# A change to a kernel

A Trainium2 kernel in raw Bass. Each change is traced through the code before it is run; then its result is given, and at the end why.

## The inputs

From the reference program:

~~~python
D_MODEL = 1024
BATCH = 1
SEQ = 256
DEPTH = 2
DEC_BATCH = 8
DEC_SEQ = 1
PAST_LEN = 2048
PAGE_SIZE = 128
RWKV_HEADS = 8
RWKV_HEAD_DIM = 64
RWKV_WIDTH = RWKV_HEADS * RWKV_HEAD_DIM
DECAY_LORA = 64
ICLR_LORA = 64
GATE_LORA = 128
GN_EPS = 64e-5
MLA_HEADS = 8
QK_NOPE_DIM = 64
QK_ROPE_DIM = 32
V_HEAD_DIM = 64
MLA_WIDTH = MLA_HEADS * V_HEAD_DIM
Q_LORA = 256
KV_LORA = 128
ROPE_THETA = 10000.0
MLA_SCALE = (QK_NOPE_DIM + QK_ROPE_DIM) ** -0.5
Q_BLOCK = 128
RWKV_PROJ = 3 * RWKV_WIDTH + DECAY_LORA + ICLR_LORA + GATE_LORA
MLA_PROJ = Q_LORA + KV_LORA + QK_ROPE_DIM
IN_PROJ = RWKV_PROJ + MLA_PROJ
MIX_WIDTH = RWKV_WIDTH + MLA_WIDTH
N_MEM = 256
MEM_HEADS = 4
MEM_HEAD_DIM = D_MODEL // MEM_HEADS
D_FF = 2816
RMS_EPS = 1e-6
kernel_name = 'hymba_rwkv7_mla_macaron_step'
~~~

The reference program's inputs, by name, type and shape:

~~~text
x_prompt: float32 [1, 256, 1024]
x_sample: float32 [8, 1, 1024]
cache_ckv: float32 [2, 160, 128, 128]
cache_krope: float32 [2, 160, 128, 32]
state_wkv: float32 [2, 8, 8, 64, 64]
state_shift: float32 [2, 8, 1792]
cache_mem_k: float32 [2, 8, 256, 4, 256]
cache_mem_v: float32 [2, 8, 256, 4, 256]
page_table: int32 [8, 16]
mem_prompt: float32 [1, 256, 1024]
norm_ffn1: float32 [2, 1024]
ffn1_w_gate: float32 [2, 1024, 2816]
ffn1_w_up: float32 [2, 1024, 2816]
ffn1_w_down: float32 [2, 2816, 1024]
norm_mix: float32 [2, 1024]
w_in: float32 [2, 1024, 2208]
shift_mu: float32 [2, 1792]
rwkv_w0: float32 [2, 512]
rwkv_w_up: float32 [2, 64, 512]
rwkv_a0: float32 [2, 512]
rwkv_a_up: float32 [2, 64, 512]
rwkv_g_up: float32 [2, 128, 512]
rwkv_k_k: float32 [2, 512]
rwkv_k_a: float32 [2, 512]
rwkv_r_k: float32 [2, 8, 64]
rwkv_gn_w: float32 [2, 512]
rwkv_gn_b: float32 [2, 512]
mla_q_norm: float32 [2, 256]
mla_w_uq: float32 [2, 256, 768]
mla_kv_norm: float32 [2, 128]
mla_w_uk: float32 [2, 128, 8, 64]
mla_w_uv: float32 [2, 128, 8, 64]
w_out: float32 [2, 1024, 1024]
norm_cross: float32 [2, 1024]
norm_mem: float32 [2, 1024]
mem_w_q: float32 [2, 1024, 1024]
mem_w_k: float32 [2, 1024, 1024]
mem_w_v: float32 [2, 1024, 1024]
mem_w_o: float32 [2, 1024, 1024]
norm_ffn2: float32 [2, 1024]
ffn2_w_gate: float32 [2, 1024, 2816]
ffn2_w_up: float32 [2, 1024, 2816]
ffn2_w_down: float32 [2, 2816, 1024]
norm_final: float32 [1024]
~~~

## The kernel

This version passes the check below. Parts that the changes do not touch are left out, as marked.

~~~python
from contextlib import ExitStack
import numpy as np
import concourse.bass as bass
from concourse import mybir
ALU = mybir.AluOpType
ACT = mybir.ActivationFunctionType
AX = mybir.AxisListType
F32 = mybir.dt.float32
I32 = mybir.dt.int32
P = 128
DEPTH, D, SEQ, NS = 2, 1024, 256, 8
NT = SEQ + NS
KD = D // P
FF = 2816
KF = FF // P
H, HD = 8, 64
NJ = H // 2
RW = 14
NOPE, ROPE, CL = 64, 32, 128
QT = 2
PAST, PAGE = 2048, 128
JS = PAST // P
PER = 8
SV_STEP = 15
CHUNK = 64
LEVELS = 6
MH, MD, NM = 4, 256, 256
MLA_SCALE = (NOPE + ROPE) ** -0.5
MEM_SCALE = MD ** -0.5
RMS_EPS, GN_EPS = 1e-6, 64e-5
DECAY_C = float(np.exp(-0.5))
NEG = -1e30
VEC = {}
# ... lines 34 to 37 left out
NV = sum(t for _, t in VEC.values())
CON = {}
# ... lines 40 to 43 left out
NC_ = sum(t for _, t in CON.values())
SW = {}
# ... lines 46 to 48 left out
NSW = sum(t for _, t in SW.values())
C_IN, C_OUT, C_Q, C_MEMK, C_MEMV, C_O = 0, 9, 13, 17, 21, 25
C_BLOCKS = 29
C_SLOTS = 2
class Signal:
    def __init__(self, name, sem, total, where, unit):
        self.name, self.sem, self.unit, self.where = name, sem, unit, where
        self.base, self.per = total
        self.count = {"before": 0, "layer": 0, "after": 0}
    def by(self, instruction, times=1):
        instruction.then_inc(self.sem, self.unit)
        self.count[self.where["phase"]] += times
    def grant(self, engine):
        engine.sem_inc(self.sem, self.unit)
        self.count["before"] += 1
    def at(self, k):
        phase = self.where["phase"]
        if phase == "before":
            return self.sem, self.unit * k
        if phase == "after":
            return self.sem, self.unit * (self.base + DEPTH * self.per + k)
        return self.sem, self.where["layer"] * (self.unit * self.per) + (k + self.base) * self.unit
class Milestone:
    def __init__(self, shared, place):
        self.shared, self.place = shared, place
    def by(self, instruction):
        self.shared.by(instruction)
        self.place = self.shared.count["layer"]
    def at(self, k):
        return self.shared.at(self.place)
MILESTONES = {
# ... lines 80 to 86 left out
MILESTONE_OF = {name: shared for shared, names in MILESTONES.items() for name in names.split()}
class Chain:
    def __init__(self, engine, done):
        self.engine, self.done = engine, done
    def __call__(self, instruction, signal=None):
        signal = signal or self.done
        signal.by(instruction)
        events = 1 if isinstance(signal, Milestone) else signal.count[signal.where["phase"]]
        self.engine.wait_ge(*signal.at(events))
class Region:
    def __init__(self, tensor, start, end):
        self.tensor, self.at, self.end = tensor, start, end
    def take(self, *dims, parts=P):
        n = int(np.prod(dims))
        assert self.at + n <= self.end, (self.at, n, self.end)
        ap = self.tensor[0:parts, self.at:self.at + n]
        self.at += n
        if len(dims) > 1:
            names = "abcd"[:len(dims)]
            ap = ap.rearrange(f"p ({' '.join(names)}) -> p {' '.join(names)}",
                              **{x: d for x, d in zip(names[1:], dims[1:])})
        return ap
def build(nc, t, totals):
# ... lines 110 to 112 left out
    def signal(name):
        if name in MILESTONE_OF:
            if name not in milestones:
                milestones[name] = Milestone(signal(MILESTONE_OF[name]), totals.get(name, 1))
            return milestones[name]
        if name not in signals:
            unit = 16 if "loaded" in name or "spread" in name or name == "stored" else 1
            signals[name] = Signal(name, ctx.enter_context(nc.semaphore(name)), totals.get(name, (0, 0)), where, unit)
        return signals[name]
    def sbuf(name, shape, dtype=F32):
        return ctx.enter_context(nc.sbuf_tensor(name, shape, dtype))
    with ctx:
        ctx.enter_context(nc.allow_non_contiguous_dma("small strided pieces"))
        bank = [ctx.enter_context(nc.psum_tensor(f"bank{i}", [P, 512], F32)) for i in range(8)]
# ... lines 127 to 142 left out
        ARENA = 25140
        arena = sbuf("arena", [P, ARENA])
        vec_dram = nc.dram_tensor("sample_vectors", (6, NS, H * HD), F32, kind="Internal").ap()
        out_dram = nc.dram_tensor("sample_outputs", (NS, H * HD), F32, kind="Internal").ap()
        def c(name, *dims):
            at, n = CON[name]
            ap = con[:, at:at + n]
            return ap if not dims else ap.rearrange("p (a b) -> p a b", a=dims[0])
        def v(name, k=0):
            at, _ = VEC[name]
            return vec[:, at + k:at + k + 1]
        def sw(name, **dims):
            at, n = SW[name]
            ap = small[:, at:at + n]
            return ap.rearrange(f"p ({' '.join(dims)}) -> p {' '.join(dims)}", **dims) if dims else ap
# ... lines 158 to 164 left out
        MIX = r.at
        r = Region(arena, MIX, ARENA)
        rows1 = r.at
        ptmp = r.take(2, NT + 1)
# ... lines 169 to 192 left out
        past_kr = [r.take(JS * ROPE), r.take(JS * ROPE)]
        r = Region(arena, past2, rows0)
        past_ckv.append(r.take(JS * CL))
        past_kr.append(r.take(JS * ROPE))
        r = Region(arena, rows0, rows0 + 5 * 512)
        s_rows = [r.take(PAST)]
        s_pt = r.take(JS, H)
        s_o = r.take(2, CL)
        r = Region(arena, rows1, past2)
        s_rows.append(r.take(PAST))
        r = Region(arena, MIX, ARENA)
        AR = r.take(NJ, 2, P)
        Bt = r.take(NJ, P)
        Kt = r.take(NJ, P)
        din = r.take(NJ, P)
        tok = r.take(4, 512)
        U = r.take(H * HD)
        Z = r.take(3, NJ * P)
        dcm = r.take(NJ, P)
        wstat = r.take(NT)
        SOLVE = r.at
        MR_b = r.take(H, 2 * P)
        MR_k = r.take(H, 2 * P)
        Ml = r.take(H, P)
        X = r.take(H, P)
        XT = r.take(H, P)
        Y = r.take(H, P)
        G, Y0, WT = Ml.rearrange("p a b -> p (a b)")[:, 0:512], X.rearrange("p a b -> p (a b)")[:, 0:512], Y[:, 0:NJ, :]
        dex, dinv = X[:, 0:NJ, :], X[:, NJ:H, :]
        r = Region(ring_b[:].rearrange("p u k n -> p (u k n)"), 0, 2 * KF * P)
        logw = r.take(NJ, NT)
        cum = r.take(NJ, SEQ)
        iclr = r.take(NJ, NT)
        kk = r.take(NJ, NT)
        w1 = r.take(NJ, NT)
        svb = r.take(6, HD)
        r = Region(ring_a[:].rearrange("p u g k n -> p (u g k n)"), 0, 4 * KD * P)
        S = r.take(32, HD)
        w2 = Region(r.tensor, r.at, r.end).take(NJ, NT)
        St = r.take(32, HD)
        r = Region(sq[:].rearrange("p k n -> p (k n)"), 3 * NT, KD * NT)
        lora = r.take(NT)
        sv = r.take(NJ, 6, NS)
        sv_tok = Region(r.tensor, 0, 3 * NT).take(NJ * P)
        svv = r.take(32)
        skk = r.take(32)
        so = r.take(32)
        so_tok = r.take(NJ * P)
        r = Region(arena, SOLVE, ARENA)
        gate = r.take(NJ, NT)
        bonus = r.take(NJ, NT)
        e1 = r.take(NJ, NT)
        e2 = r.take(NJ, NT)
        mixT = hT
        r = Region(arena, 0, ARENA)
        memg = r.take(KD, NM)
        KT = r.take(KD, NM)
        V = r.take(2, D)
# ... lines 251 to 260 left out
        def mm(out, lhsT, rhs, start=True, stop=True):
            return nc.tensor.matmul(out, lhsT, rhs, start=start, stop=stop)
        def tp(out, in_, n=P):
            return nc.tensor.transpose(out, in_, ident[0:n, 0:n])
        kept = {}
        def wait_apart(engine, *waits):
            for s, value in waits:
                engine.wait_ge(s, value)
            if engine.engine in kept:
                engine.reg_alu(kept[engine.engine], kept[engine.engine], 16 * 3, ALU.bitwise_and)
        def keep_register(engine):
            kept[engine.engine] = engine.alloc_register("kept")
            engine.reg_mov(kept[engine.engine], 16 * 3)
        def use_register(engine):
            engine.wait_ge(signal("inputs_loaded").sem, engine.snap(kept[engine.engine]))
# ... lines 276 to 283 left out
            def ffn(f, layer):
                gu, down = t[f"ffn{f + 1}_gu"], t[f"ffn{f + 1}_down"]
                with sp.Fori(0, KF // 2) as i:
                    for u in range(2):
                        sp.wait_ge(*signal(f"gu_used{u}").at(f * (KF // 2) + i))
                        signal(f"gu_loaded{u}").by(
                            sp.dma_start(ring_a[:, u], gu[layer, 2 * i + u]), KF // 2)
                with sp.Fori(0, KD // 2) as i:
                    for u in range(2):
                        sp.wait_ge(*signal(f"down_used{u}").at(f * (KD // 2) + i))
                        signal(f"down_loaded{u}").by(
                            sp.dma_start(ring_b[:, u], down[layer, 2 * i + u]), KD // 2)
            def used(n):
                for first, name in ((C_O, "cross_ready"), (C_MEMV, "v_ready"), (C_MEMK, "kt_ready"),
                                    (C_Q, "mq_ready"), (C_OUT, "mix_ready"), (C_IN, "proj_ready")):
                    if n >= first:
                        return signal(name).at(2 * (n - first) + 2)
            def blocks(layer):
                for n in range(C_BLOCKS):
                    sp.wait_ge(*(used(n - C_SLOTS) if n >= C_SLOTS else signal("cross_ready").at(0)))
                    signal(f"block_loaded{n % C_SLOTS}").by(
                        sp.dma_start(ring_c[:, n % C_SLOTS], t["blocks"][layer, n]))
# ... lines 306 to 312 left out
        def _(pool):
# ... lines 314 to 320 left out
            def gather(b):
                at = bass.IndirectOffsetOnAxis(ap=rows_idx[:, b:b + 1], axis=0)
                signal(f"past_loaded{b % 3}").by(pool.indirect_dma_start(past_ckv[b % 3], None, ckv_rows, at))
                signal(f"past_loaded{b % 3}").by(pool.indirect_dma_start(past_kr[b % 3], None, kr_rows, at))
            where["phase"] = "layer"
            keep_register(pool)
            with pool.Fori(0, DEPTH) as layer:
# ... lines 328 to 345 left out
                for b in range(3, NS):
# ... lines 347 to 358 left out
                    signal("svb_loaded").by(
                        pool.dma_start(svv, vec_dram[5].rearrange("b (g v) -> (b g) v", v=32)))
                wait_apart(pool, stored.at(3))
                wait_apart(pool, signal("state_ready").at(1))
                stored.by(pool.dma_start(t["o_wkv_s"][layer], S.rearrange("p a b -> p (a b)")))
# ... lines 364 to 367 left out
                signal("so_loaded").by(pool.dma_start(so_tok[0:NS, :], out_dram))
                wait_apart(pool, stored.at(4))
                for T in range(2):
                    for n in range(1, LEVELS):
# ... lines 372 to 375 left out
                        for g in range(2):
# ... lines 377 to 379 left out
                            signal("level_ready").by(ins)
                wait_apart(pool, signal("z_out").at(4))
                stored.by(pool.dma_start(t["o_wkv"][layer], Z[:, 1, :].rearrange("p (j v) -> p j v", j=NJ)))
                wait_apart(pool, stored.at(5))
                wait_apart(pool, signal("rwkv_mixed").at(NJ))
                signal("mem_loaded").by(pool.dma_start(memg, t["mem"]))
                def load_keys(b):
                    if b >= 2:
                        wait_apart(pool, signal("mem_k_used").at(b - 1))
                    signal(f"mem_k_loaded{b % 2}").by(
                        pool.dma_start(mem_k[:, b % 2, :], t["mem_k"][layer, b].rearrange("p a b -> p (a b)")))
                def load_values(b):
                    if b >= 2:
                        wait_apart(pool, signal("mem_v_used").at(b - 1))
                    signal(f"mem_v_loaded{b % 2}").by(
                        pool.dma_start(mem_v[:, b % 2, :], t["mem_v"][layer, b].rearrange("p a b -> p (a b)")))
# ... lines 396 to 405 left out
                for b in range(2, NS):
                    load_values(b)
                wait_apart(pool, stored.at(7))
            use_register(pool)
            where["phase"] = "after"
            wait_apart(pool, signal("final_ready").at(1))
            stored.by(pool.dma_start(t["y"], hT[:]))
            wait_apart(pool, stored.at(1))
        @block.tensor
        def _(pe):
            def sum_squares(into=6, memory=False):
                signal("sumsq_ready").by(mm(bank[into][:, 0:NT], ones[:], mem_squares if memory else squares))
            def ffn(f):
# ... lines 419 to 442 left out
            def block_of(n):
                pe.wait_ge(*signal(f"block_loaded{n % C_SLOTS}").at(n // C_SLOTS + 1))
                return ring_c[:, n % C_SLOTS, :]
            def project(first, tile, n, rhs, ready, width=NT, h=None):
                blk = first + tile // 2
                if tile % 2 == 0:
                    block_of(blk)
                w = ring_c[:, blk % C_SLOTS, :].rearrange("p (u k n) -> p u k n", u=2, k=KD)
                for k in range(KD):
                    if h and tile == 0 and k % (KD // 2) == 0:
                        pe.wait_ge(*signal("h_ready").at(h + 2 * k // KD))
                    last = mm(bank[n][:, 0:width], w[:, tile % 2, k, :], rhs[:, k, 0:width], k == 0, k == KD - 1)
                signal(ready).by(last)
                return last
# ... lines 457 to 514 left out
                def scores(u):
                    qt, h0, nh = units[u]
                    if u >= 2:
                        pe.wait_ge(*signal("score_out").at(u - 1))
                    for i in range(nh):
                        h, n = h0 + i, (qt + 1) * P
                        out = bank[u % 2][:, i * n:i * n + n]
                        mm(out, qlat[:, h, qt * P:qt * P + P], ckv[:, 0:n], True, False)
                        last = mm(out, qr[:, h // 4, qt * P:qt * P + P], kr_group[:, h % 4, 0:n], False, True)
                    signal("score_ready").by(last)
# ... lines 525 to 547 left out
            def sample_attention():
# ... lines 549 to 565 left out
                def ckv_t_out(m):
                    return signal("ckv_t_act" if m % 2 else "ckv_t_dve").at(m // 2 + 1)
                def bank7_read(s):
                    if 0 < s <= 8:
                        pe.wait_ge(*signal("wa_out").at(s))
                    elif 8 < s <= SV_STEP:
                        pe.wait_ge(*signal("kk_norm_out").at(min(s, 12) - 8))
                    elif s > SV_STEP:
                        pe.wait_ge(*signal("sv_tok_ready").at(1))
# ... lines 575 to 592 left out
                def scores(m):
                    b, n = m // 4, m % 4
                    pe.wait_ge(*ckv_t_out(m))
                    if n == 0:
                        pe.wait_ge(*signal("kr_t_out").at(b + 1))
                    if m >= 2:
                        pe.wait_ge(*signal("s_rows_out").at(m - 1))
                    out = bank[4 + m % 2]
                    mm(out[0:H, 0:512], qlat[:, :, SEQ + b], ckv_t[:, 4 * n:4 * n + 4, :], True, False)
                    for g in range(4):
                        last = mm(out[0:H, g * P:g * P + P], qr_group[:, g, :, b], kr_t[:, b % 2, n * P:n * P + P], False, g == 3)
                    signal("s_ready").by(last)
                def turn_probabilities(b):
                    wait_apart(pe, signal("s_exp_ready").at(b + 1))
                    if b:
                        wait_apart(pe, signal("pt_out").at(b))
                    for j in range(JS):
                        last = tp(bank[3][:, j * H:j * H + H], s_rows[b % 2][0:H, j * P:j * P + P], H)
                    signal("pt_ready").by(last)
                def values(b):
                    pe.wait_ge(*signal("pt_out").at(b + 1))
                    if b:
                        pe.wait_ge(*signal("sample_out").at(b))
                    mm(bank[6][0:H, P:2 * P], ckv[:, SEQ + b:SEQ + b + 1].broadcast_to([P, H]), ident)
                    for j in range(JS):
                        last = mm(bank[6][0:H, 0:P], s_pt[:, j, :], past_ckv[b % 3][:, j * CL:j * CL + CL],
                                  j == 0, j == JS - 1)
                    signal("pv_ready").by(last)
                def turn_outputs(b):
                    wait_apart(pe, signal("o_rows").at(b + 1))
                    if b:
                        wait_apart(pe, signal("sample_out").at(b))
                    signal("o_turned").by(tp(bank[6][:, 256:256 + H], s_o[0:H, b % 2, :], H))
# ... lines 626 to 633 left out
                for m in range(4 * NS + 6):
# ... lines 635 to 642 left out
                    if m >= 7:
                        stage, b = (turn_probabilities, values, turn_outputs, None)[(m - 7) % 4], (m - 7) // 4
                        if stage and b < NS:
                            stage(b)
            def rwkv():
                pe.wait_ge(*signal("omla_out").at(NJ))
                wait_apart(pe, signal("so_loaded").at(1))
                for j in range(NJ):
                    last = tp(bank[5][:, j * NS:j * NS + NS], so_tok[0:NS, j * P:j * P + P], NS)
                signal("so_turned").by(last)
                pe.wait_ge(*signal("so_out").at(1))
                for T in range(2):
                    solve(T)
                    for cc in range(2):
                        chunk(T, cc)
                    outputs(T)
                pe.wait_ge(*signal("rwkv_out").at(2))
                pe.wait_ge(*signal("z_out").at(4))
                for j in range(NJ):
                    last = mm(bank[j][:, 0:NT], c("blk"), oT[:, j, :])
                signal("gn_mean").by(last)
                pe.wait_ge(*signal("rkr_ready").at(1))
                for j in range(NJ):
                    last = mm(bank[4 + j][:, 0:NT], c("blk"), e1[:, j, :])
                signal("bonus_ready").by(last)
                pe.wait_ge(*signal("gn_squared").at(1))
                pe.wait_ge(*signal("centred").at(1))
                for j in range(NJ):
                    last = mm(bank[j][:, 0:NT], c("blk"), e2[:, j, :])
                signal("gn_var").by(last)
                pe.wait_ge(*signal("bonus_out").at(1))
                pe.wait_ge(*signal("gd_ready").at(1))
                for j in range(NJ):
                    last = mm(bank[4 + j][:, 0:NT], sw("g_up")[:, j * P:j * P + P], wstat)
                signal("gate_up").by(last)
            def head(n):
                return 2 * (n % NJ) + n // NJ
            def solve(T):
                pe.wait_ge(*signal("operands_ready").at(T + 1))
                if T:
                    pe.wait_ge(*signal("rwkv_out").at(T))
                turned = [AR[:, :, 0, :], Bt, Kt, p[:, 8:12, T * P:T * P + P]]
                for n, src in enumerate(turned):
                    for j in range(NJ):
                        last = tp(bank[n][:, j * P:j * P + P], src[:, j, :])
                    signal("tok_turned").by(last)
                for n in range(4):
                    for i in range(2):
                        m = 2 * n + i
                        o0, j = HD * (m // NJ), m % NJ
                        last = mm(bank[4 + n][:, 256 * i:256 * i + 256], Bt[o0:o0 + HD, j, :],
                                  AR[o0:o0 + HD, j, :, :])
                    signal("pairs_ready").by(last)
                for n in range(4):
                    pe.wait_ge(*signal("tok_out").at(4 * T + n + 1))
                    for i in range(2):
                        m = 2 * n + i
                        o0, j = HD * (m // NJ), m % NJ
                        last = mm(bank[n][:, 256 * i:256 * i + 256], Kt[o0:o0 + HD, j, :],
                                  AR[o0:o0 + HD, j, :, :])
                    signal("pairs_ready").by(last)
                for g in range(2):
                    pe.wait_ge(*signal("mb_out").at(4 * T + g + 1))
                    for j in range(NJ):
                        last = mm(bank[4 + g][:, j * P:j * P + P], AR[HD * g:HD * g + HD, j, 0, :],
                                  Bt[HD * g:HD * g + HD, j, :])
                    signal("pairs_ready").by(last)
                pe.wait_ge(*signal("mk_out").at(4 * T + 4))
                for n in range(1, LEVELS):
                    for g in range(2):
                        k = 2 * (T * (LEVELS - 1) + n - 1) + g + 1
                        pe.wait_ge(*signal("level_ready").at(k))
                        pe.wait_ge(*signal("x_out").at(k + 2 * T))
                        for i in range(4):
                            m = 4 * g + i
# ... lines 718 to 740 left out
                for m in range(H):
                    h = head(m)
                    o0 = HD * (h % 2)
                    last = mm(bank[6][o0:o0 + HD, (h // 2) * P:(h // 2) * P + P], tok[:, 0, h * HD:h * HD + HD],
                              XT[:, m, :])
                signal("wt_ready").by(last)
            def chunk(T, cc):
                n, o0 = 2 * T + cc, CHUNK * cc
                if n:
                    pe.wait_ge(*signal("z_out").at(n))
                if cc == 0:
                    pe.wait_ge(*signal("wt_out").at(T + 1))
                if n == 0:
                    pe.wait_ge(*signal("z_cleared").at(1))
                for j in range(NJ):
                    last = mm(bank[0][o0:o0 + CHUNK, j * P:j * P + P], WT[:, j, o0:o0 + CHUNK],
                              Z[:, n % 3, j * P:j * P + P])
                signal("u_ready").by(last)
                pe.wait_ge(*signal("u_out").at(n + 1))
                for j in range(NJ):
                    cols = slice(j * P, j * P + P)
                    mm(bank[1][:, cols], tok[o0:o0 + CHUNK, 1, cols], U[o0:o0 + CHUNK, cols], True, False)
                    last = mm(bank[1][:, cols], tok[o0:o0 + CHUNK, 2, cols], tok[o0:o0 + CHUNK, 3, cols], False, True)
                signal("z_ready").by(last)
            def outputs(T):
                for j in range(NJ):
                    out = bank[2][:, j * P:j * P + P]
                    for cc in range(2):
                        nc.tensor.matmul(out[:, CHUNK * cc:CHUNK * cc + CHUNK], Z[:, (2 * T + cc) % 3, j * P:j * P + P],
                                         AR[:, j, 1, CHUNK * cc:CHUNK * cc + CHUNK], start=cc == 0, stop=False,
                                         skip_group_check=True)
                    for i in range(2):
                        h, m = 2 * j + i, NJ * i + j
                        part = out[HD * i:HD * i + HD, :]
                        nc.tensor.matmul(part, U[:, h * HD:h * HD + HD], MR_b[:, m, P:2 * P], start=False,
                                         stop=False, skip_group_check=True)
                        last = nc.tensor.matmul(part, tok[:, 3, h * HD:h * HD + HD], MR_k[:, m, P:2 * P],
                                                start=False, stop=True, skip_group_check=True)
                signal("rwkv_ready").by(last)
            def mix_out():
                def half(n, half):
                    w = block_of(C_OUT + n // 2).rearrange("p (u k n) -> p u k n", u=2, k=KD)
                    for j in range(NJ):
                        k = j if half else NJ + j
                        if half:
                            pe.wait_ge(*signal("rwkv_mixed").at(j + 1))
                        last = mm(bank[4 + n % 4][:, 0:NT], w[:, n % 2, k, :], mixT[:, k, :], k == NJ, k == NJ - 1)
                    return last
                pe.wait_ge(*signal("gate_out").at(1))
                for n in range(4):
                    half(n, 0)
                for n in range(KD):
                    if n >= 4:
                        pe.wait_ge(*signal("mix_added").at(n - 3))
                        half(n, 0)
                    signal("mix_ready").by(half(n, 1))
            def cross():
                pe.wait_ge(*signal("squares_added").at(KD))
# ... lines 799 to 834 left out
                def scores(u):
                    qt, hp = units[u]
                    if u >= 2:
                        pe.wait_ge(*signal("m_less_max").at(u - 1))
                    for i in range(2):
                        for dt in range(2):
                            k = 2 * (2 * hp + i) + dt
                            last = mm(bank[4 + u % 2][:, i * NM:i * NM + NM], q[:, k, qt * P:qt * P + P], KT[:, k, :],
                                      dt == 0, dt == 1)
                    signal("m_score_ready").by(last)
# ... lines 845 to 924 left out
        def _(act):
            chain = Chain(act, signal("act_step"))
            def run(out, in_, func=ACT.Copy, done=None, **more):
                chain(nc.scalar.activation(out, in_, func, **more), signal(done) if done else None)
            def root(ap):
                k = signal("root_ready").count[where["phase"]] + 1
                act.wait_ge(*signal("inverse_ready").at(k))
                run(ap, ap, ACT.Sqrt, "root_ready")
            def root_of_norm(width=NT):
                run(spare[:, 0:1], spare[:, 0:1], ACT.Sqrt)
                root(rstd[:, 0:width])
            def ffn(f):
                with act.Fori(0, KF // 2) as i:
                    for u in range(2):
                        at = f * (KF // 2) + i
                        act.wait_ge(*signal(f"gate_ready{u}").at(at + 1))
                        act.wait_ge(*signal(f"hidden_ready{u}").at(at))
                        signal(f"silu_ready{u}").by(
                            nc.scalar.activation(silu[:, u, :], bank[u][:, 0:NT], ACT.Silu), KF // 2)
            def mixing():
# ... lines 945 to 964 left out
                def exponentials(u):
                    act.wait_ge(*signal("score_less_max").at(u + 1))
                    run(prob[:, u % 2, :], prob[:, u % 2, :], ACT.Exp, "exp_ready", scale=MLA_SCALE)
# ... lines 968 to 1002 left out
                for m in range(4 * NS + 6):
                    if m < 4 * NS and m % 4 == 0:
                        act.wait_ge(*signal("kr_turned").at(m // 4 + 1))
                        if m >= 8:
                            act.wait_ge(*signal("s_ready").at(m - 4))
                        run(kr_t[:, m // 4 % 2, :], bank[7][:, 0:512], done="kr_t_out")
                    if m < 4 * NS and m % 2:
                        act.wait_ge(*signal("turned").at(m + 1))
                        if m >= 4:
                            act.wait_ge(*signal("s_ready").at(m - 3))
# ... lines 1013 to 1015 left out
                    if 0 <= m - 2 < 4 * NS:
                        b, n = (m - 2) // 4, (m - 2) % 4
                        act.wait_ge(*signal("s_ready").at(m - 1))
                        if n == 0 and b >= 2:
                            act.wait_ge(*signal("pt_ready").at(b - 1))
                        run(s_rows[b % 2][0:H, n * 512:n * 512 + 512], bank[4 + m % 2][0:H, 0:512], done="s_rows_out")
                        if n == 3:
                            act.wait_ge(*signal("s_bias_ready").at(b + 1))
                            bias = s_stat[0:H, 0, b:b + 1]
                            run(s_stat[0:H, 1, b:b + 1], s_max[0:H, b, 4:5], ACT.Exp, scale=MLA_SCALE, bias=bias)
                            run(s_rows[b % 2][0:H, :], s_rows[b % 2][0:H, :], ACT.Exp, "s_exp_ready", scale=MLA_SCALE,
                                bias=bias, accum_out=s_stat[0:H, 2, b:b + 1])
                    if m < 4 * NS and m % 4:
                        prepare_rwkv(3 * (m // 4) + m % 4 - 1)
                    if m >= 7 and (m - 7) % 4 == 0:
                        b = (m - 7) // 4
                        act.wait_ge(*signal("pt_ready").at(b + 1))
                        if b:
                            act.wait_ge(*signal("pv_ready").at(b))
                        run(s_pt.rearrange("p a b -> p (a b)"), bank[3][:, 0:P], done="pt_out")
                for j in range(NJ):
                    act.wait_ge(*signal("omla_ready").at(j + 1))
                    run(mixT[:, NJ + j, :], bank[j][:, 0:NT], done="omla_out")
            def rwkv():
                act.wait_ge(*signal("sample_out").at(NS))
                act.wait_ge(*signal("stored").at(3))
                for T in range(2):
                    act.wait_ge(*signal("decays").at(T + 1))
                    ts = slice(T * P, T * P + P)
                    run(dex, dex, ACT.Exp)
                    run(din, cum[:, :, ts], ACT.Exp)
                    run(dinv, cum[:, :, ts], ACT.Exp, "decays_ready", scale=-1.0)
                    for n in range(4):
                        act.wait_ge(*signal("tok_turned").at(4 * T + n + 1))
                        run(tok[:, n, :], bank[n][:, 0:512], done="tok_out", scale=-1.0 if n == 1 else 1.0)
                    for n in range(1, LEVELS):
                        for g in range(2):
                            k = 2 * (T * (LEVELS - 1) + n - 1) + g + 1
                            act.wait_ge(*signal("y_ready").at(k))
                            if n > 1:
                                act.wait_ge(*signal("xy_ready").at(k - 2))
                            run(Y[:, 4 * g:4 * g + 4, :].rearrange("p a b -> p (a b)"), bank[g][:, 0:512], done="y_out")
                    act.wait_ge(*signal("g_ready").at(T + 1))
                    run(G, bank[6][:, 0:512], done="g_out")
                    act.wait_ge(*signal("y0_ready").at(T + 1))
                    run(Y0, bank[7][:, 0:512], done="y0_out")
                    act.wait_ge(*signal("wt_ready").at(T + 1))
                    run(WT.rearrange("p a b -> p (a b)"), bank[6][:, 0:512], done="wt_out")
                    act.wait_ge(*signal("rwkv_ready").at(T + 1))
                    run(oT[:, :, T * P:T * P + P], bank[2][:, 0:512].rearrange("p (j t) -> p j t", j=NJ),
                        done="rwkv_out")
                act.wait_ge(*signal("z_out").at(4))
                run(wstat, p[:, 13, :], ACT.Sigmoid, "gd_ready")
                act.wait_ge(*signal("centred").at(1))
                act.wait_ge(*signal("bonus_ready").at(1))
                run(e2.rearrange("p a b -> p (a b)"), oT_flat, ACT.Square, "gn_squared")
                run(spare[:], spare[:], ACT.Sqrt)
                root(e2.rearrange("p a b -> p (a b)"))
                act.wait_ge(*signal("gate_up").at(1))
                for j in range(NJ):
                    run(gate[:, j, :], bank[4 + j][:, 0:NT], done="gate_out" if j == NJ - 1 else None)
            oT_flat = oT.rearrange("p a b -> p (a b)")
            def cross():
# ... lines 1079 to 1087 left out
                def rows(n):
                    return m_rows[:, 2 * n:2 * n + 2, :].rearrange("p b m -> p (b m)")
# ... lines 1090 to 1092 left out
                def exponentials(u):
                    act.wait_ge(*signal("m_less_max").at(u + 1))
                    run(m_prob[:, u, :], m_prob[:, u, :], ACT.Exp, "m_exp_ready", scale=MEM_SCALE)
                exponentials(0)
                for u in range(4):
# ... lines 1098 to 1142 left out
        def _(dve):
            chain = Chain(dve, signal("dve_step"))
            def out_of(done):
                return signal(done) if done else None
            def tt(out, a, b, op, done=None):
                chain(nc.vector.tensor_tensor(out, a, b, op), out_of(done))
            def ts(out, a, s1, op0, s2=None, op1=None, done=None):
                if op1 is None:
                    chain(nc.vector.tensor_scalar(out, a, s1, None, op0), out_of(done))
                else:
                    chain(nc.vector.tensor_scalar(out, a, s1, s2, op0, op1), out_of(done))
            def stt(out, a, s, b, op0, op1, done=None):
                chain(nc.vector.scalar_tensor_tensor(out=out, in0=a, scalar=s, in1=b, op0=op0, op1=op1), out_of(done))
            def copy(out, a, done=None):
                chain(nc.vector.tensor_copy(out, a), out_of(done))
            def largest(out, a, done=None):
                chain(nc.vector.tensor_reduce(out, a, AX.X, ALU.max), out_of(done))
            def total(out, a, done=None):
                chain(nc.vector.tensor_reduce(out, a, AX.X, ALU.add), out_of(done))
            def clear(out, done=None):
                chain(nc.vector.memset(out, 0.0), out_of(done))
            def over(ap, *shape):
                return ap.rearrange("p (o n) -> p o n", o=1).broadcast_to(list(shape))
            def last_dim(ap, *shape):
                return ap.rearrange("p (n o) -> p n o", o=1).broadcast_to(list(shape))
            def flat(ap):
                return ap.rearrange("p a b -> p (a b)")
            def root_of_inverse(ap):
                k = signal("inverse_ready").count[where["phase"]] + 1
                chain(nc.vector.reciprocal(ap, ap), signal("inverse_ready"))
                dve.wait_ge(*signal("root_ready").at(k))
            def inverse_rms(out, sums, n, eps):
                ts(out, sums, 1.0 / n, ALU.mult, eps, ALU.add)
                root_of_inverse(out)
            def norm(n, gain, src, dst, done, width=NT, into=6, halves=True):
                dve.wait_ge(*signal("sumsq_ready").at(n))
                ts(rstd[:, 0:width], bank[into][:, 0:width], 1.0 / D, ALU.mult, RMS_EPS, ALU.add)
                root_of_inverse(rstd[:, 0:width])
                for k in range(KD):
                    stt(dst[:, k, 0:width], src[:, k, 0:width], gain(k), rstd[:, 0:width], ALU.mult, ALU.mult,
                        done if k == KD - 1 or k == KD // 2 - 1 and halves else None)
            def add_square(src, into, part):
                n = src.shape[-1]
                tt(sq[:, part, 0:n], src, src, ALU.mult)
                tt(into[:, 0:n], into[:, 0:n], sq[:, part, 0:n], ALU.add, "squares_added")
# ... lines 1188 to 1217 left out
            def mixing():
# ... lines 1219 to 1285 left out
                for m in range(4 * NS + 6):
                    if m < 4 * NS and m % 2 == 0:
                        dve.wait_ge(*signal("turned").at(m + 1))
                        if m >= 4:
                            dve.wait_ge(*signal("s_ready").at(m - 3))
# ... lines 1291 to 1323 left out
            def prepare_rwkv(s):
# ... lines 1325 to 1342 left out
                if s == 13:
                    stt(flat(kc), flat(w1), 1.0, flat(kc), ALU.add, ALU.mult)
                    tt(flat(iclr), flat(iclr), flat(kk), ALU.mult)
                if s == 14:
                    for n, src in ((2, kc), (3, kk), (4, iclr), (5, vv)):
                        copy(sv[:, :, n, :], src[:, :, SEQ:NT])
                    dve.wait_ge(*signal("sv_decay").at(1))
                    copy(sv[:, :, 0, :], rr[:, :, SEQ:NT], "sv_ready")
            def step_samples(s):
                full = [P, 32, HD]
                def by_key(n):
                    return over(svb[:, n, :], *full)
# ... lines 1355 to 1364 left out
                if s == 4:
                    tt(S, S, St, ALU.subtract)
                if s == 5:
                    tt(St, last_dim(svv, *full), by_key(2), ALU.mult)
# ... lines 1369 to 1371 left out
                    tt(St, S, by_key(0), ALU.mult)
                if s == 8:
                    total(so, St, "so_ready")
            def rwkv():
                dve.wait_ge(*signal("omla_out").at(NJ))
                dve.wait_ge(*signal("stored").at(3))
                dve.wait_ge(*signal("so_turned").at(1))
                copy(oT[:, :, SEQ:NT], bank[5][:, 0:NJ * NS].rearrange("p (a b) -> p a b", a=NJ), "so_out")
                clear(Z[:, 0, :], "z_cleared")
                for T in range(2):
                    cols = slice(T * P, T * P + P)
                    if T:
                        dve.wait_ge(*signal("rwkv_ready").at(T))
                    tt(dex, cum[:, :, cols], logw[:, :, cols], ALU.subtract, "decays")
                    dve.wait_ge(*signal("decays_ready").at(T + 1))
                    tt(AR[:, :, 0, :], kk[:, :, cols], dex, ALU.mult)
                    tt(AR[:, :, 1, :], rr[:, :, cols], din, ALU.mult)
                    tt(Bt, iclr[:, :, cols], dinv, ALU.mult)
                    tt(Kt, kc[:, :, cols], dinv, ALU.mult, "operands_ready")
                    for i in range(4):
                        dve.wait_ge(*signal("pairs_ready").at(10 * T + i + 1))
                        tt(MR_b[:, 2 * i:2 * i + 2, :], bank[4 + i][:, 0:512].rearrange("p (h n) -> p h n", h=2),
                           over(c("mb"), P, 2, 2 * P), ALU.mult, "mb_out")
                    for i in range(4):
                        dve.wait_ge(*signal("pairs_ready").at(10 * T + i + 5))
                        tt(MR_k[:, 2 * i:2 * i + 2, :], bank[i][:, 0:512].rearrange("p (h n) -> p h n", h=2),
                           over(c("mk"), P, 2, 2 * P), ALU.mult, "mk_out")
                    four = [P, 4, P]
                    for g in range(2):
                        hs = slice(4 * g, 4 * g + 4)
                        dve.wait_ge(*signal("pairs_ready").at(10 * T + g + 9))
                        tt(X[:, hs, :], bank[4 + g][:, 0:512].rearrange("p (h n) -> p h n", h=4),
                           over(c("neg0"), *four), ALU.mult)
                        tt(X[:, hs, :], X[:, hs, :], over(ident, *four), ALU.add)
                        tt(XT[:, hs, :], MR_b[:, hs, 0:P], over(c("lvl")[:, 0:P], *four), ALU.mult)
                        tt(XT[:, hs, :], XT[:, hs, :], over(ident, *four), ALU.add, "x_out")
                    for n in range(1, LEVELS):
                        for g in range(2):
                            hs = slice(4 * g, 4 * g + 4)
                            dve.wait_ge(*signal("xy_ready").at(2 * (T * (LEVELS - 1) + n - 1) + g + 1))
                            if n < LEVELS - 1:
                                tt(flat(X[:, hs, :]), flat(X[:, hs, :]), bank[2 + g][:, 0:512], ALU.subtract)
                            tt(flat(XT[:, hs, :]), flat(XT[:, hs, :]), bank[4 + g][:, 0:512], ALU.subtract, "x_out")
                    dve.wait_ge(*signal("y0_out").at(T + 1))
                    for cc in range(2):
                        n, o0 = 2 * T + cc, CHUNK * cc
                        tt(dcm, over(c("blk"), P, NJ, P),
                           din[:, :, o0 + CHUNK - 1:o0 + CHUNK].broadcast_to([P, NJ, P]), ALU.mult)
                        dve.wait_ge(*signal("u_ready").at(n + 1))
                        tt(U[o0:o0 + CHUNK, :], bank[0][o0:o0 + CHUNK, 0:512], Y0[o0:o0 + CHUNK, :], ALU.add, "u_out")
                        dve.wait_ge(*signal("z_ready").at(n + 1))
                        tt(Z[:, (n + 1) % 3, :], Z[:, n % 3, :], bank[1][:, 0:512], ALU.add)
                        tt(Z[:, (n + 1) % 3, :], Z[:, (n + 1) % 3, :], flat(dcm), ALU.mult, "z_out")
                dve.wait_ge(*signal("rwkv_out").at(2))
                tt(flat(e1), flat(rr), flat(kc), ALU.mult)
                for j in range(NJ):
                    ts(e1[:, j, :], e1[:, j, :], v("r_k", j), ALU.mult, done="rkr_ready" if j == NJ - 1 else None)
                dve.wait_ge(*signal("gn_mean").at(1))
                for j in range(NJ):
# ... lines 1431 to 1437 left out
                for j in range(NJ):
                    ts(e2[:, j, :], bank[j][:, 0:NT], 1.0 / HD, ALU.mult, GN_EPS, ALU.add)
                root_of_inverse(flat(e2))
                dve.wait_ge(*signal("gate_out").at(1))
# ... lines 1442 to 1450 left out
            def cross():
                dve.wait_ge(*signal("stored").at(5))
                norm(3, lambda k: v("cross", k), xT, hT, "h_ready", into=5)
                clear(mem_squares)
                dve.wait_ge(*signal("mem_loaded").at(1))
                for k in range(KD):
                    add_square(memg[:, k, :], mem_squares, k % 2)
                dve.wait_ge(*signal("stored").at(5))
                norm(4, lambda k: v("mem", k), memg, memg, "memg_ready", NM, halves=False)
                for n in range(8):
                    dve.wait_ge(*signal("v_ready").at(n + 1))
                    copy(V[:, n % 2, (n // 2) * 256:(n // 2) * 256 + 256], bank[4 + n % 2][:, 0:256], "v_out")
                def less_max(u):
                    ps = bank[4 + u % 2][:, 0:512].rearrange("p (h k) -> p h k", h=2)
                    pr = m_prob[:, u, :].rearrange("p (h k) -> p h k", h=2)
                    dve.wait_ge(*signal("m_score_ready").at(u + 1))
                    largest(m_st[:, 6, 0:2], ps)
                    tt(pr, ps, last_dim(m_st[:, 6, 0:2], P, 2, NM), ALU.subtract, "m_less_max")
# ... lines 1469 to 1502 left out
            with dve.Fori(0, DEPTH) as layer:
# ... lines 1504 to 1512 left out
                norm(5, lambda k: v("ffn2", k), xT, hT, "h_ready")
                dve.wait_ge(*signal("stored").at(7))
                ffn(1)
            use_register(dve)
# ... lines 1517 to 1523 left out
    def put(name, a):
        at, n = CON[name]
        con[:, at:at + n] = a.reshape(P, n)
# ... lines 1527 to 1543 left out
    def level(s, t, n):
        return (s // (2 << n) == t // (2 << n)) & (s // (1 << n) % 2 == 0) & (t // (1 << n) % 2 == 1)
# ... lines 1546 to 1550 left out
def kernel(**inputs):
# ... lines 1552 to 1554 left out
    L = DEPTH
    def cols(w, n):
        _, k, m = w.shape
        return w.reshape(L, k // P, P, m // n, n).transpose(0, 3, 2, 1, 4)
    def rows(v):
        return v.reshape(L, -1, P).transpose(0, 2, 1)
# ... lines 1561 to 1568 left out
    def pairs(w):
        t = cols(w, P)
        return t.reshape(L, t.shape[1] // 2, 2, P, KD, P).transpose(0, 1, 3, 2, 4, 5).reshape(L, -1, P, 2 * D)
# ... lines 1572 to 1600 left out
    for _ in range(2):
        nc = bacc.Bacc("TRN2", target_bir_lowering=False, num_devices=1)
        t = {k: nc.dram_tensor(f"in_{k}", v.shape, mybir.dt.from_np(v.dtype), kind="ExternalInput").ap()
             for k, v in arrays.items()}
        t.update({k: nc.dram_tensor(f"out_{k}", s, F32, kind="ExternalOutput").ap() for k, s in outs.items()})
# ... lines 1606 to 1620 left out
~~~

## The check

Each version is built for the chip and then run in the instruction-level simulator with its race detector on. The run must end, and the outputs must be finite and agree with the reference within bounds. A version can fail by a data race, a semaphore race, a deadlock, NaN or inf, wrong values, a read of memory that it has not written, or a refusal by the build. The simulator fills memory that was never written with NaN and refuses most reads of bytes that still belong to an earlier tile.

## Change 1, to the kernel above

~~~diff
--- before.py
+++ after.py
@@ -201,10 +201,10 @@
         r = Region(arena, rows1, past2)
         s_rows.append(r.take(PAST))
         r = Region(arena, MIX, ARENA)
-        AR = r.take(NJ, 2, P)
-        Bt = r.take(NJ, P)
-        Kt = r.take(NJ, P)
-        din = r.take(NJ, P)
+        AR = [r.take(NJ, 2, P)]
+        Bt = [r.take(NJ, P)]
+        Kt = [r.take(NJ, P)]
+        din = [r.take(NJ, P)]
         tok = r.take(4, 512)
         U = r.take(H * HD)
         Z = r.take(3, NJ * P)
@@ -218,7 +218,7 @@
         XT = r.take(H, P)
         Y = r.take(H, P)
         G, Y0, WT = Ml.rearrange("p a b -> p (a b)")[:, 0:512], X.rearrange("p a b -> p (a b)")[:, 0:512], Y[:, 0:NJ, :]
-        dex, dinv = X[:, 0:NJ, :], X[:, NJ:H, :]
+        dex, dinv = [X[:, 0:NJ, :]], [X[:, NJ:H, :]]
         r = Region(ring_b[:].rearrange("p u k n -> p (u k n)"), 0, 2 * KF * P)
         logw = r.take(NJ, NT)
         cum = r.take(NJ, SEQ)
@@ -230,6 +230,10 @@
         S = r.take(32, HD)
         w2 = Region(r.tensor, r.at, r.end).take(NJ, NT)
         St = r.take(32, HD)
+        r = Region(r.tensor, 0, r.end)
+        AR.append(r.take(NJ, 2, P))
+        for half in (Bt, Kt, din, dex, dinv):
+            half.append(r.take(NJ, P))
         r = Region(sq[:].rearrange("p k n -> p (k n)"), 3 * NT, KD * NT)
         lora = r.take(NT)
         sv = r.take(NJ, 6, NS)
@@ -681,7 +685,8 @@
                 pe.wait_ge(*signal("operands_ready").at(T + 1))
                 if T:
                     pe.wait_ge(*signal("rwkv_out").at(T))
-                turned = [AR[:, :, 0, :], Bt, Kt, p[:, 8:12, T * P:T * P + P]]
+                    pe.wait_ge(*signal("z_out").at(2 * T))
+                turned = [AR[T][:, :, 0, :], Bt[T], Kt[T], p[:, 8:12, T * P:T * P + P]]
                 for n, src in enumerate(turned):
                     for j in range(NJ):
                         last = tp(bank[n][:, j * P:j * P + P], src[:, j, :])
@@ -690,22 +695,22 @@
                     for i in range(2):
                         m = 2 * n + i
                         o0, j = HD * (m // NJ), m % NJ
-                        last = mm(bank[4 + n][:, 256 * i:256 * i + 256], Bt[o0:o0 + HD, j, :],
-                                  AR[o0:o0 + HD, j, :, :])
+                        last = mm(bank[4 + n][:, 256 * i:256 * i + 256], Bt[T][o0:o0 + HD, j, :],
+                                  AR[T][o0:o0 + HD, j, :, :])
                     signal("pairs_ready").by(last)
                 for n in range(4):
                     pe.wait_ge(*signal("tok_out").at(4 * T + n + 1))
                     for i in range(2):
                         m = 2 * n + i
                         o0, j = HD * (m // NJ), m % NJ
-                        last = mm(bank[n][:, 256 * i:256 * i + 256], Kt[o0:o0 + HD, j, :],
-                                  AR[o0:o0 + HD, j, :, :])
+                        last = mm(bank[n][:, 256 * i:256 * i + 256], Kt[T][o0:o0 + HD, j, :],
+                                  AR[T][o0:o0 + HD, j, :, :])
                     signal("pairs_ready").by(last)
                 for g in range(2):
                     pe.wait_ge(*signal("mb_out").at(4 * T + g + 1))
                     for j in range(NJ):
-                        last = mm(bank[4 + g][:, j * P:j * P + P], AR[HD * g:HD * g + HD, j, 0, :],
-                                  Bt[HD * g:HD * g + HD, j, :])
+                        last = mm(bank[4 + g][:, j * P:j * P + P], AR[T][HD * g:HD * g + HD, j, 0, :],
+                                  Bt[T][HD * g:HD * g + HD, j, :])
                     signal("pairs_ready").by(last)
                 pe.wait_ge(*signal("mk_out").at(4 * T + 4))
                 for n in range(1, LEVELS):
@@ -767,7 +772,7 @@
                     out = bank[2][:, j * P:j * P + P]
                     for cc in range(2):
                         nc.tensor.matmul(out[:, CHUNK * cc:CHUNK * cc + CHUNK], Z[:, (2 * T + cc) % 3, j * P:j * P + P],
-                                         AR[:, j, 1, CHUNK * cc:CHUNK * cc + CHUNK], start=cc == 0, stop=False,
+                                         AR[T][:, j, 1, CHUNK * cc:CHUNK * cc + CHUNK], start=cc == 0, stop=False,
                                          skip_group_check=True)
                     for i in range(2):
                         h, m = 2 * j + i, NJ * i + j
@@ -1039,12 +1044,13 @@
             def rwkv():
                 act.wait_ge(*signal("sample_out").at(NS))
                 act.wait_ge(*signal("stored").at(3))
+                def decays(T):
+                    act.wait_ge(*signal("decays").at(T + 1))
+                    run(dex[T], dex[T], ACT.Exp)
+                    run(din[T], cum[:, :, T * P:T * P + P], ACT.Exp)
+                    run(dinv[T], cum[:, :, T * P:T * P + P], ACT.Exp, "decays_ready", scale=-1.0)
+                decays(0)
                 for T in range(2):
-                    act.wait_ge(*signal("decays").at(T + 1))
-                    ts = slice(T * P, T * P + P)
-                    run(dex, dex, ACT.Exp)
-                    run(din, cum[:, :, ts], ACT.Exp)
-                    run(dinv, cum[:, :, ts], ACT.Exp, "decays_ready", scale=-1.0)
                     for n in range(4):
                         act.wait_ge(*signal("tok_turned").at(4 * T + n + 1))
                         run(tok[:, n, :], bank[n][:, 0:512], done="tok_out", scale=-1.0 if n == 1 else 1.0)
@@ -1055,6 +1061,8 @@
                             if n > 1:
                                 act.wait_ge(*signal("xy_ready").at(k - 2))
                             run(Y[:, 4 * g:4 * g + 4, :].rearrange("p a b -> p (a b)"), bank[g][:, 0:512], done="y_out")
+                        if T == 0 and n == 2:
+                            decays(1)
                     act.wait_ge(*signal("g_ready").at(T + 1))
                     run(G, bank[6][:, 0:512], done="g_out")
                     act.wait_ge(*signal("y0_ready").at(T + 1))
@@ -1378,16 +1386,24 @@
                 dve.wait_ge(*signal("so_turned").at(1))
                 copy(oT[:, :, SEQ:NT], bank[5][:, 0:NJ * NS].rearrange("p (a b) -> p a b", a=NJ), "so_out")
                 clear(Z[:, 0, :], "z_cleared")
+                def operands(T, part):
+                    cols = slice(T * P, T * P + P)
+                    if part == 0:
+                        tt(dex[T], cum[:, :, cols], logw[:, :, cols], ALU.subtract, "decays")
+                    if part == 1:
+                        dve.wait_ge(*signal("decays_ready").at(T + 1))
+                        tt(AR[T][:, :, 0, :], kk[:, :, cols], dex[T], ALU.mult)
+                    if part == 2:
+                        tt(AR[T][:, :, 1, :], rr[:, :, cols], din[T], ALU.mult)
+                    if part == 3:
+                        tt(Bt[T], iclr[:, :, cols], dinv[T], ALU.mult)
+                    if part == 4:
+                        tt(Kt[T], kc[:, :, cols], dinv[T], ALU.mult, "operands_ready")
+                for part in range(5):
+                    operands(0, part)
                 for T in range(2):
-                    cols = slice(T * P, T * P + P)
                     if T:
                         dve.wait_ge(*signal("rwkv_ready").at(T))
-                    tt(dex, cum[:, :, cols], logw[:, :, cols], ALU.subtract, "decays")
-                    dve.wait_ge(*signal("decays_ready").at(T + 1))
-                    tt(AR[:, :, 0, :], kk[:, :, cols], dex, ALU.mult)
-                    tt(AR[:, :, 1, :], rr[:, :, cols], din, ALU.mult)
-                    tt(Bt, iclr[:, :, cols], dinv, ALU.mult)
-                    tt(Kt, kc[:, :, cols], dinv, ALU.mult, "operands_ready")
                     for i in range(4):
                         dve.wait_ge(*signal("pairs_ready").at(10 * T + i + 1))
                         tt(MR_b[:, 2 * i:2 * i + 2, :], bank[4 + i][:, 0:512].rearrange("p (h n) -> p h n", h=2),
@@ -1412,11 +1428,15 @@
                             if n < LEVELS - 1:
                                 tt(flat(X[:, hs, :]), flat(X[:, hs, :]), bank[2 + g][:, 0:512], ALU.subtract)
                             tt(flat(XT[:, hs, :]), flat(XT[:, hs, :]), bank[4 + g][:, 0:512], ALU.subtract, "x_out")
+                        if T == 0:
+                            if n == 1:
+                                dve.wait_ge(*signal("stored").at(4))
+                            operands(1, n - 1)
                     dve.wait_ge(*signal("y0_out").at(T + 1))
                     for cc in range(2):
                         n, o0 = 2 * T + cc, CHUNK * cc
                         tt(dcm, over(c("blk"), P, NJ, P),
-                           din[:, :, o0 + CHUNK - 1:o0 + CHUNK].broadcast_to([P, NJ, P]), ALU.mult)
+                           din[T][:, :, o0 + CHUNK - 1:o0 + CHUNK].broadcast_to([P, NJ, P]), ALU.mult)
                         dve.wait_ge(*signal("u_ready").at(n + 1))
                         tt(U[o0:o0 + CHUNK, :], bank[0][o0:o0 + CHUNK, 0:512], Y0[o0:o0 + CHUNK, :], ALU.add, "u_out")
                         dve.wait_ge(*signal("z_ready").at(n + 1))
~~~

### Trace

1. The hunks in order.
 - Region setup: `AR`, `Bt`, `Kt`, `din`, `dex`, `dinv` become lists. Entry 0 keeps its arena bytes, and entry 1 is carved from `ring_a` starting at 0.
 - PE `solve`: operands take `[T]`, and for T=1 a wait on `z_out` at 2 is added.
 - PE `outputs`: `AR[T]`.
 - ACT `rwkv`: `decays(0)` runs before the loop and `decays(1)` after level n=2 of T=0.
 - DVE `rwkv`: `operands(0, 0..4)` run before the loop. `operands(1, n-1)` runs after each level of T=0, with a wait on `stored` at 4 at n=1. `din[T]` feeds `dcm`.

2. Space. The region is `4 * KD * P` = 4096 elements. `S` takes 32*64 = 2048 (0..2048). `w2` is 4*264 = 1056 from 2048, and `St` is 2048..4096. The new region starts at 0: `AR[1]` 0..1024, `Bt[1]` 1024..1536, `Kt[1]` 1536..2048, `din[1]` 2048..2560, `dex[1]` 2560..3072, `dinv[1]` 3072..3584. The assertion holds. `S` already uses this tensor with the same `take`, so the dtype is unchanged. Slices such as `Bt[T][64:128]` and `AR[T][64:128]` share a start partition, as before.

3. Are `S` and `St` dead when entry 1 is first written? The first write is `tt(dex[T], ...)` with T=1 at 2560..3072, inside `St`. The printed last use of `St` is `total(so, St, "so_ready")` on DVE. It is chained, and `so_turned` depends on it through the output path. `AR[1]` overlaps `S`, which `stored.by(pool.dma_start(t["o_wkv_s"][layer], S...))` reads. Pool waits `stored.at(3)` before issuing it, so it is the fourth store. DVE waits `stored.at(4)` = 64 plus the layer offset. The Trainium skill states that only the full multiple of 16 means all data moved. Could a fifth store supply part of that count? Pool waits `stored.at(4)` first, and store 5 also needs `z_out.at(4)`, so it cannot. `w2` shares bytes with `St`, so its contents were already given up when `St` was written.

4. Can that wait hang? Pool passes `wait_apart(pool, stored.at(4))` before its `for T in range(2)` level loop. PE level 1 needs `level_ready`, so by the time DVE holds `xy_ready` 1 and 2 the store has completed. No cycle arises.

5. The ACT/DVE handshake for T=1. DVE finishes n=1 (`x_out`), then issues `operands(1,0)`, which increments `decays` to 2. ACT at n=2 waits `y_ready` 3 and 4 and gives `y_out` 3 and 4. It then enters `decays(1)`, waiting `decays` >= 2, which DVE supplies without needing n=2. DVE at n=2 waits `xy_ready` 3 and 4, whose producers need `y_out` 3 and 4, and ACT gave those before `decays(1)`. DVE then waits `decays_ready` >= 2 in part 1. ACT next goes to n=3. No cycle. n=1..5 gives parts 0..4, so `operands_ready` reaches 2 after n=5.

6. Semaphore ambiguity. The second `decays` increment comes after `xy_ready` 1, which follows `y_out` from ACT, and ACT passed `decays` >= 1 before that. The second `decays_ready` needs DVE's second `decays`, which comes after its wait for 1. The second `operands_ready` comes after PE work behind its wait for 1. Each wait has one meeting increment.

7. The barrier lost in `solve(1)`. Before, `operands_ready` at 2 came after DVE's chunk work of T=0, and now it comes before. Which bank reads did it guard? `tp` rewrites banks 0..3 first. Bank 0 is read for `U`, and bank 1 is read by `tt(Z..., bank[1]...)`. Both precede `z_out` 2, which the new wait covers. Bank 2 is read by ACT before `rwkv_out` 1, which is waited. Banks 2, 3, 4 and 5 level reads by DVE come earlier in its chained order. For banks 6 and 7, `wt_out` is waited in `chunk` at cc=0, and `y0_out` comes before `wt_out` on chained ACT. All banks are covered.

8. SBUF rewrites in T=1. `tok` is written after `tok_turned` 5 and up, which follows PE's `rwkv_out` 1 wait, so `outputs(0)` has finished reading it. `MR_b` is written by DVE after `rwkv_ready` at 1, which is kept, and then `pairs_ready` 11. `X` is first rewritten after `pairs_ready` 19. The old `dex` write into `X` at T=1 is gone, so `Y0` (the same bytes) has only its `U` reads on DVE, which finish earlier. `Y` and `WT` are rewritten after `y_ready` 11, behind PE's chunk reads. `Ml` is written by Pool on lines left out. It reads `MR_b` of T=1, whose `mb_out` 5 and up still follow `rwkv_ready`.

9. Does anything disturb a live `[0]` buffer? `din[0]` is read by `dcm` at T=0, and in T=0 ACT now writes only ring bytes. Originally T=1 rewrote `AR` after `rwkv_ready`; now `AR[0]` simply stays. `AR[1]` is complete before `solve(1)` through `operands_ready` 2, and `outputs(1)` reads `AR[1]`. In T=1 the `dcm` reads `din[1]`, written by ACT before `decays_ready` 2, which DVE waited for. `dinv[0]` is `X[:, 4:8]`. The first `X` write at T=0 follows DVE's own part 4 and `pairs_ready` 9, as it did before.

10. Inputs at their new, earlier time: `cum`, `logw`, `kk`, `iclr`, `rr` and `kc` cover all columns and were complete for T=0. Reading them earlier adds no need for a later writer.

11. Could the SP refill `ring_a` for the second FFN while `AR[1]` is live? `gu_used{u}.at(11 + 0)` is already met by the first FFN, so the gate must lie elsewhere. The main SP order is left out. However, the gu loop at i=1 and beyond of `ffn(1)` waits for PE to use weights after mixing and cross. Mixing needs ring_c blocks from `blocks(layer)`, so `ffn(1)` placed ahead of `blocks` would hang the passing code. So `blocks` comes first, and its last block waits `used(26)`, which is `cross_ready.at(4)`. That follows PE's `outputs(1)` and `z_out` 4, and so DVE's `din[1]` reads. The next layer's `S` load is later still.

12. Names and lists. ACT's removed `ts` and DVE's removed loop `cols` have no printed later use. `half` in the setup loop is shadowed inside `mix_out`. Unprinted parts of `solve` and `rwkv` could name the lists, but the printed lines show no such use. Totals are recomputed by `for _ in range(2)`, so the counts follow the new order.

13. Weighing. The riskiest new access is `tt(AR[T][:, :, 0, :], ...)` for T=1 over the bytes of `S`. It is closed by `dve.wait_ge(*signal("stored").at(4))`. The second risk, PE overwriting bank 1, is closed by the added `z_out` wait. The refill of `ring_a` is closed by the blocks order. The forecast is a pass, with remaining doubt only in lines left out.

Verdict before the run: it passes the check (chance of passing: 88 in 100).

### Result

The version passed the check.

## Why change 1 passed

A near version failed with a data race:

~~~text
PsumBankConflict: PSUM bank conflict (core 0): PE WRITE(bank1) and the earlier DVE READ(bank1) both use PSUM bank 1, partitions 0-31, and nothing orders them: the earlier instruction is DVE instruction #415 and engine PE is only synchronized with DVE instructions through #414.
Prior Instruction I-6980 : DVE TensorTensor wait:S[z_ready]>=R[DVE_tmp_6238] out=[dt.float32@arena_set+9840:[[25140, 128], [1, 512]]] in=[dt.float32@arena_set+9328:[[25140, 128], [1, 512]], dt.float32@bank1_set:[[512, 128], [1, 512]]] op=AluOpType.add  update:S[dve_step]++1
[cut]
~~~

From that version to this one:

~~~diff
--- before.py
+++ after.py
@@ -686,4 +686,5 @@
                 if T:
                     pe.wait_ge(*signal("rwkv_out").at(T))
+                    pe.wait_ge(*signal("z_out").at(2 * T))
                 turned = [AR[T][:, :, 0, :], Bt[T], Kt[T], p[:, 8:12, T * P:T * P + P]]
                 for n, src in enumerate(turned):
~~~

The weakest place is the start of `solve(1)`. There `turned` transposes into banks 0 to 3 while DVE may still run the second chunk of T=0. In the original kernel, `operands_ready` at 2 was incremented after that chunk on chained DVE, so PE's wait also covered `tt(Z[:, (n + 1) % 3, :], Z[:, n % 3, :], bank[1][:, 0:512], ALU.add)`. The change issues `operands(1, 4)` after level 5 of T=0, before both chunks, so the count no longer covers them. `rwkv_out` at 1 does not either: `outputs(0)` uses `Z` slots 0 and 1, not the last update.

The near version lacks `pe.wait_ge(*signal("z_out").at(2 * T))`. The message names a DVE add reading bank 1 after `z_ready`, #415, with PE synchronized only through #414. PE waits for `z_out` at 1 before the second chunk, so #415 is that chunk's add, and #414 is likely its `u_out` instruction. The PE writer is likely the second transpose group of `solve(1)`. With the wait, `z_out` 2 follows the read.

The deciding rule is in the message and agrees with the Trainium skill on PSUM: accesses by two engines to one bank and quadrant must be ordered. The `S` bytes reused by `AR[1]` are separately guarded by `stored.at(4)`.

On a chip. No chip run of this version is shown, and a pass in the simulator leaves that open.

The trace in hindsight. The forecast was right. Step 7 decided it: it found that `operands_ready` 2 had moved ahead of the chunk work and that bank 1's read is covered only by `z_out` 2. Steps 3 and 4 rightly closed the `S` reuse with the fourth store. Step 9 is false in "in T=0 ACT now writes only ring bytes": ACT also writes `tok`, `Y`, `G`, `Y0`, `WT` and `oT` there; only `decays(1)` is confined to the ring, and none of the others touches `din[0]`. Other recounts hold: 3584 of 4096 elements, `pairs_ready` 19, `y_ready` 11, `cross_ready` 4. Steps 8, 11 and 12 leaned on left-out lines (the `Ml` writer, SP's order, unseen uses of the lists); the pass settles those for the simulator only.

To carry over. When operand preparation is moved earlier in a raw Bass pipeline, list every older read that its completion signal used to cover, PSUM reads in particular, and find the wait that covers each one now.
